# A change to a kernel

A Trainium2 kernel in raw Bass. Each change is traced through the code before it is run; then its result is given, and at the end why.

## The inputs

From the reference program:

~~~python
D_MODEL = 1024
BATCH = 1
SEQ = 256
DEPTH = 2
HEAD_DIM = 64
ROT_DIM = HEAD_DIM // 4
ROPE_THETA = 500000.0
Q_BLOCK = 128
NEG = -1e30
EPS = 1e-6
NSA_HEADS = 8
NSA_GROUPS = 2
NSA_REP = NSA_HEADS // NSA_GROUPS
CMP_LEN = 32
CMP_STRIDE = 16
CMP_HIDDEN = 256
SEL_LEN = 64
SEL_BLOCKS = 16
WINDOW = 512
DSA_HEADS = 8
IDX_HEADS = 8
IDX_DIM = 64
DSA_TOPK = 256
PEER_HEADS = 8
PEER_QDIM = 256
N_KEYS = 128
N_EXPERTS = N_KEYS * N_KEYS
PEER_HALF_TOPK = 16
PEER_TOPK = 16
PEER_TOKEN_BLOCK = 128
PLE_DIM = 256
MIX_A = NSA_HEADS * HEAD_DIM
MIX_B = DSA_HEADS * HEAD_DIM
IN_SIZES = (
    MIX_A,
    6 * NSA_GROUPS * HEAD_DIM,
    3 * NSA_HEADS,
    MIX_B,
    2 * HEAD_DIM,
    IDX_HEADS * IDX_DIM,
    IDX_DIM,
    IDX_HEADS,
    2 * D_MODEL,
)
IN_COLS = sum(IN_SIZES)
kernel_name = 'hybrid_nsa_dsa_peer_ple'
_drawn_inputs = setup_inputs
def setup_inputs(seed: int = 0) -> dict:
    key = jax.random.key(seed)
    ks = jax.random.split(key, 24)
    f32 = jnp.float32
    L = DEPTH
    def nrm(k, shape, scale):
        return jax.random.normal(k, shape, f32) * scale
    def gain(k, shape):
        return 1.0 + 0.05 * jax.random.normal(k, shape, f32)
    offset = jax.random.randint(ks[2], (BATCH, 1), 0, 1024, dtype=jnp.int32)
    positions = offset + jnp.arange(SEQ, dtype=jnp.int32)[None, :]
    return {
        'x': nrm(ks[0], (BATCH, SEQ, D_MODEL), 1.0),
        'p': nrm(ks[1], (DEPTH, BATCH, SEQ, PLE_DIM), 1.0),
        'positions': positions,
        'attn_norm': gain(ks[3], (L, D_MODEL)),
        'w_in': nrm(ks[4], (L, D_MODEL, IN_COLS), D_MODEL ** -0.5),
        'nsa_qk_gain': gain(ks[5], (L, 4, HEAD_DIM)),
        'cmp_pos': nrm(ks[6], (L, 2, CMP_LEN, HEAD_DIM), 0.1),
        'cmp_w1': nrm(ks[7], (L, 2, CMP_LEN * HEAD_DIM, CMP_HIDDEN), (CMP_LEN * HEAD_DIM) ** -0.5),
        'cmp_w2': nrm(ks[8], (L, 2, CMP_HIDDEN, HEAD_DIM), CMP_HIDDEN ** -0.5),
        'dsa_qk_gain': gain(ks[9], (L, 2, HEAD_DIM)),
        'w_branch_a': nrm(ks[10], (L, MIX_A, D_MODEL), MIX_A ** -0.5),
        'w_branch_b': nrm(ks[11], (L, MIX_B, D_MODEL), MIX_B ** -0.5),
        'w_out': nrm(ks[12], (L, D_MODEL, D_MODEL), 0.5 * D_MODEL ** -0.5),
        'ffn_norm': gain(ks[13], (L, D_MODEL)),
        'peer_wq': nrm(ks[14], (L, D_MODEL, PEER_HEADS * PEER_QDIM), D_MODEL ** -0.5),
        'peer_sub_keys': nrm(ks[15], (L, 2, N_KEYS, PEER_QDIM // 2), (PEER_QDIM // 2) ** -0.5),
        'peer_u': nrm(ks[16], (L, N_EXPERTS, D_MODEL), D_MODEL ** -0.5),
        'peer_v': nrm(ks[17], (L, N_EXPERTS, D_MODEL), PEER_HEADS ** -0.5),
        'ple_w': nrm(ks[18], (L, PLE_DIM, D_MODEL), PLE_DIM ** -0.5),
        'ple_gate_w': nrm(ks[19], (L, D_MODEL, D_MODEL), D_MODEL ** -0.5),
        'ple_norm': gain(ks[20], (L, D_MODEL)),
    }
def setup_inputs(seed=0):
    import zlib
    import numpy as np
    out = dict(_drawn_inputs(seed))
    spreads = {}
    factors = {'nsa_qk_gain': 3.166, 'dsa_qk_gain': 2.887}
    for name, (base, spread) in spreads.items():
        noise = np.random.default_rng([zlib.crc32(name.encode()), seed]).standard_normal(out[name].shape)
        drawn = base * np.exp(spread * noise) if base else spread * noise
        out[name] = jnp.asarray(drawn.astype(out[name].dtype))
    for name, factor in factors.items():
        out[name] = (out[name] * factor).astype(out[name].dtype)
    return out
~~~

## The kernel

This version passes the check below. Parts that the changes do not touch are left out, as marked.

~~~python
from contextlib import ExitStack
import concourse.bass as bass
from concourse import mybir
F32 = mybir.dt.float32
F32R = mybir.dt.float32r
BF16 = mybir.dt.bfloat16
I32 = mybir.dt.int32
U32 = mybir.dt.uint32
ALU = mybir.AluOpType
ACT = mybir.ActivationFunctionType
AX = mybir.AxisListType
P = 128
DEPTH, SEQ, D = 2, 256, 1024
NT = SEQ // P
NK = D // P
HD = 64
HEADS = 8
ROT2 = HD // 8
EPS = 1e-6
NEG = -1e30
GONE = -3e38
SCALE = HD ** -0.5
CMP_STRIDE, CMP_LEN, NCMP = 16, 32, 15
CP = 16
TOPK_ROUNDS = 64 // 8
PICKS = 16
NKEYS = 128
PLE = 256
C_NQ, C_KS, C_KW, C_DQ, C_KB, C_IQ, C_IK = 0, 512, 640, 768, 1280, 1344, 1856
C_VS, C_VW, C_CK, C_CV, C_VB, C_NG, C_IW = 1920, 2048, 2176, 2304, 2432, 2496, 2520
ROW = 2528
ROPE_SLOTS, NORM_SLOTS = 30, 21
ROW_BLOCKS = [(b * 512, min(512, ROW - b * 512)) for b in range((ROW + 511) // 512)]
BLK = 1024
B_ROW = 0
B_GATE = B_ROW + 4 * len(ROW_BLOCKS)
B_W1 = B_GATE + 16
B_BR = B_W1 + 8
B_OUT = B_BR + 8
B_WQ = B_OUT + 8
B_EXP = B_WQ + 16
NCHUNK = 128
B_PLEW = B_EXP + 2 * NCHUNK
B_PLEG = B_PLEW + 2
RING = 2
PAIRS = -(-(B_PLEG + 8) // 2)
PAIRS += -PAIRS % RING
ACT_HOTS = (1, 1)
BODY = 2
Q_GA, Q_GF, Q_GAIN, Q_CGAIN = 0, 8, 16, 16 + NORM_SLOTS * HD
Q_POS = Q_CGAIN + HD
Q_W2 = Q_POS + 32
Q_SUB = Q_W2 + 4 * HD
Q_END = Q_SUB + 2 * NKEYS
Q_PT = Q_END
Q_PLEN = Q_PT + 2 * SEQ
NPARAM = Q_PLEN + D
T_NQ, T_DQ, T_IQ, T_KS, T_KW, T_KB, T_IK = 0, 4, 8, 12, 14, 16, 17
T_SRC = [c + 128 * j for c in (C_NQ, C_DQ, C_IQ) for j in range(4)]
ITEMS = [(b, t, hf) for b in range(3) for t in range(NT) for hf in range(2)]
def build(nc, x_in, stream, params, positions, inv_freq, out):
    ctx = ExitStack()
    with ctx:
        def sb(name, shape, dt=F32):
            return ctx.enter_context(nc.sbuf_tensor(name, shape, dt))
        layer_sems = []
        def sem(name, cleared=True):
            s = ctx.enter_context(nc.semaphore(name))
            if cleared:
                layer_sems.append(s)
            return s
        ps = ctx.enter_context(nc.psum_tensor("ps", [P, 8, 512], F32))
        x = sb("x", [P, NT, D])
        hT = sb("hT", [P, NK, SEQ])
        hs = sb("hs", [P, 2, NK * SEQ], F32R)
        split = sb("split", [P, 2, 2, 2, BLK], F32R)
        wgt = sb("wgt", [P, 2, 2, SEQ], F32R)
        ring = sb("ring", [P, RING, 2, BLK])
        pT = sb("pT", [P, 2 * SEQ])
        ident = sb("ident", [P, P])
        iota = sb("iota", [P, P])
        causal = sb("causal", [P, SEQ])
        cmask = sb("cmask", [P, NT, CP])
# ... lines 84 to 97 left out
        G = big[:, :].rearrange("p (t i) -> p t i", t=SEQ)
        used = [0]
        def carve(n, *dims, **kw):
            a = big[:, used[0]:used[0] + n]
            used[0] += n
            assert used[0] <= SEQ * NKEYS
            return a.rearrange(*dims, **kw) if dims else a
# ... lines 105 to 110 left out
        Z = carve(2 * 16 * 2 * CP, "p (v j g n) -> p v j g n", v=2, j=16, g=2)
# ... lines 112 to 114 left out
        vcblk = carve(HEADS * HD, "p (h d) -> p h d", h=HEADS)
        kc = carve(HD)
        kcT = carve(2 * CP)
        relu = carve(HEADS * SEQ, "p (h s) -> p h s", h=HEADS)
        score = carve(NT * SEQ, "p (t s) -> p t s", t=NT)
        dmask = carve(NT * SEQ, "p (t s) -> p t s", t=NT)
        over = used[0]
        cdup = carve(NT * 4 * P, "p (t s c) -> p t s c", t=NT, s=4)
# ... lines 123 to 127 left out
        pc = carve(NT * P, "p (t c) -> p t c", t=NT)
# ... lines 129 to 145 left out
        which = carve(2 * NT * 128, "p (v t h k) -> p v t h k", v=2, t=NT, h=HEADS)
        whichf = carve(2 * NT * 128, "p (v t h k) -> p v t h k", v=2, t=NT, h=HEADS)
        picks = carve(3 * NT * 128, "p (v t h k) -> p v t h k", v=3, t=NT, h=HEADS)
        expo = carve(NT * 128, "p (t h k) -> p t h k", t=NT, h=HEADS)
# ... lines 150 to 163 left out
        sg = small[:, 92:140].rearrange("p (t s) -> p t s", t=NT)
# ... lines 165 to 170 left out
        csum = small[:, 352:368].rearrange("p (t h) -> p t h", t=NT)
        ccoef = small[:, 368:384].rearrange("p (t h) -> p t h", t=NT)
# ... lines 173 to 178 left out
        def bank(b, lo=0, hi=512):
            return ps[:, b, lo:hi]
# ... lines 181 to 186 left out
        pair_free = sem("pair_free", False)
# ... lines 188 to 198 left out
        row_ps = sem("row_ps")
        row_ready = sem("row_ready")
        mg_ps = sem("mg_ps")
        mg_ready = sem("mg_ready")
        cdup_ready = sem("cdup_ready")
        sg_ready = sem("sg_ready")
# ... lines 205 to 207 left out
        cmp_ps = sem("cmp_ps")
# ... lines 209 to 213 left out
        relu_ready = sem("relu_ready")
# ... lines 215 to 217 left out
        cs_exp = sem("cs_exp")
        pc_ready = sem("pc_ready")
        pcT_ps = sem("pcT_ps")
        pcT_ready = sem("pcT_ready")
        oc_ps = sem("oc_ps")
# ... lines 223 to 228 left out
        y_added = sem("y_added")
# ... lines 230 to 239 left out
        gexp_in = sem("gexp_in")
        gexp_out = sem("gexp_out")
# ... lines 242 to 246 left out
        g_ready = sem("g_ready")
        hs_ready = sem("hs_ready")
        hi_ready = sem("hi_ready")
        lo_ready = sem("lo_ready")
        plen_in = sem("plen_in")
        act_ps = sem("act_ps")
        act_ready = sem("act_ready")
# ... lines 254 to 259 left out
        ENGINES = 4
        block = ctx.enter_context(nc.Block())
        @block.sync
        def _(sp):
# ... lines 264 to 266 left out
            for s in range(RING):
                sp.dma_start(ring[:, s, :, :], stream[s]).then_inc(pair_full[s], 16)
            with sp.Fori(1, DEPTH * PAIRS // RING) as turn:
                for s in range(RING):
                    need = sp.snap(turn * RING + (s + 1 - RING))
                    src = sp.snap(turn * RING + s)
                    sp.wait_ge(pair_free, need)
                    sp.dma_start(ring[:, s, :, :],
                                 stream[bass.ds(src, 1)].rearrange("o p b c -> p (o b) c")).then_inc(pair_full[s], 16)
# ... lines 276 to 279 left out
        def _(g):
# ... lines 281 to 302 left out
            with g.Fori(0, DEPTH) as layer:
                for n, v in enumerate(rms_steps):
                    g.wait_ge(rms_in, n + 1)
                    flat = v if len(v.shape) == 2 else v.rearrange("p a b -> p (a b)")
                    g.tensor_tensor(flat, flat, minus_half[0:v.shape[0], 0:flat.shape[1]], ALU.pow).then_inc(rms_out, 1)
                g.drain().then_inc(layer_done, 1)
                g.wait_ge(layer_done, layer * ENGINES + ENGINES)
                g.sem_inc(layer_over, 1)
                for s in layer_sems:
# ... lines 312 to 314 left out
        def _(a):
# ... lines 316 to 320 left out
            def norm_squares():
                for t in range(NT):
                    a.activation(junk, x[:, t, :], ACT.Square, accum_out=ss[:, t:t + 1])
                    a.drain()
                a.drain().then_inc(squares, 1)
            def norm_hT(m, b0, gain):
                for j in range(4):
                    a.wait_ge(xT_ps, 4 * m + j + 1)
                    for k in (2 * j, 2 * j + 1):
                        src = bank(b0 + j, (k % 2) * SEQ, (k % 2 + 1) * SEQ)
                        ins = a.activation(hT[:, k, :], src, ACT.Copy,
                                           scale=1.0 if gain is None else par[:, gain + k:gain + k + 1])
                    ins.then_inc(hT_ready, 1)
            with a.Fori(0, DEPTH) as layer:
# ... lines 335 to 355 left out
                a.activation(hidT[:, :, :], bank(2, 0, 64).rearrange("p (f c) -> p f c", f=2),
                             ACT.Gelu_apprx_tanh).then_inc(hid_ready, 1)
                a.wait_ge(cmp_ps, 3)
                for half in range(2):
                    ins = a.activation(hidv[:, half, :].rearrange("p (g r n) -> p g r n", g=2, r=4),
# ... lines 361 to 363 left out
                for n in range(9):
                    a.wait_ge(qk_ps, n + 1)
                    a.activation(qkT[:, 2 * n:2 * n + 2, :], bank(4 + n % 4).rearrange("p (s t) -> p s t", s=2),
                                 ACT.Copy).then_inc(qk_ready, 1)
                for t in range(NT):
                    keys = (t + 1) * P
# ... lines 370 to 373 left out
                    for j in range(HEADS // per):
                        ins = a.activation(relu[:, j * per:(j + 1) * per, 0:keys],
                                           bank(2 * t + j).rearrange("p (h s) -> p h s", h=per), ACT.Relu, scale=SCALE)
                    ins.then_inc(relu_ready, 1)
                for t in range(NT):
                    a.wait_ge(cs_sub, t + 1)
                    a.activation(pc[:, t, :], pc[:, t, :], ACT.Exp, scale=SCALE).then_inc(cs_exp, 1)
                a.wait_ge(pcT_ps, 1)
                a.activation(relu[:, 0:1, :], bank(6, 0, 256).rearrange("p (h s) -> p h s", h=1),
                             ACT.Copy).then_inc(pcT_ready, 1)
                def exps(i):
                    _, t, _ = ITEMS[i]
                    a.wait_ge(sm_ready, i + 1)
                    if i >= 2:
                        a.wait_ge(pT_ps, i - 1)
                    for h in range(4):
                        ins = a.activation(prob[:, i % 2, h, 0:(t + 1) * P], sm[:, i % 2, h, 0:(t + 1) * P], ACT.Exp,
                                           scale=SCALE, bias=nmax[:, i, h:h + 1], accum_out=sums[:, i, h:h + 1])
                    a.drain().then_inc(prob_ready, 1)
                def copies(i):
                    _, t, _ = ITEMS[i]
                    a.wait_ge(pT_ps, i + 1)
                    if i >= 2:
                        a.wait_ge(o_ps, i - 1)
                    for b in range(t + 1):
                        ins = a.activation(probT[:, i % 2, b, :], bank(4 + b), ACT.Copy)
                    ins.then_inc(pT_ready, 1)
                for i in range(len(ITEMS)):
                    exps(i)
                    if i:
                        copies(i - 1)
                copies(len(ITEMS) - 1)
                for n in range(4):
                    a.wait_ge(yT_ps, n + 1)
                    a.activation(yT[:, n // 2, 2 * (n % 2):2 * (n % 2) + 2, :],
                                 bank(n).rearrange("p (k t) -> p k t", k=2), ACT.Copy).then_inc(yT_ready, 1)
                a.wait_ge(xn_ready, 2)
                norm_squares()
                norm_hT(1, 4, Q_GF)
                a.drain()
                a.activation(hs[:, 0, :], hT[:, :, :].rearrange("p k t -> p (k t)"), ACT.Copy).then_inc(hs_ready, 1)
                for n in range(8):
                    a.wait_ge(q_ps, n + 1)
                    a.activation(qPT[:, 2 * n:2 * n + 2, :], bank(n % 2).rearrange("p (c t) -> p c t", c=2),
                                 ACT.Copy).then_inc(q_ready, 1)
                    if n % 2:
                        for t in range(NT):
                            a.wait_ge(ks_ps, (n // 2) * 2 + t + 1)
                            a.activation(keyscore[:, t, 2 * n - 2:2 * n + 2, :],
                                         bank(2 + t).rearrange("p (c n) -> p c n", c=4), ACT.Copy).then_inc(ks_ready, 1)
                first_pair = B_EXP // 2
                turns = PAIRS // RING * 16
                def round_block(slot, blk):
                    a.activation(split[:, slot, blk, 0, :], ring[:, slot, blk, :], ACT.Copy).then_inc(hi_ready, 1)
                def gelu(j, acts, weights):
                    a.wait_ge(act_ps, acts)
                    a.wait_ge(wgt_ready, weights)
                    a.activation(act[:, j % 2, :], bank(4 + j % 2, 0, SEQ), ACT.Gelu_apprx_tanh).then_inc(act_ready, 1)
                for p, blks in ((first_pair, (0, 1)), (first_pair + 1, (0,))):
                    a.wait_ge(pair_full[p % RING], layer * turns + 16 * (p // RING + 1))
                    if p > first_pair:
                        a.wait_ge(gexp_in, 1)
                        a.activation(expo[:, :, :, :], expo[:, :, :, :], ACT.Exp).then_inc(gexp_out, 1)
                    for blk in blks:
                        round_block(p % RING, blk)
                a.wait_ge(pickT_ps, 1)
                a.activation(pickT[:, 0:2, :], bank(6).rearrange("p (v t) -> p v t", v=2), ACT.Copy).then_inc(pickT_ready, 1)
                a.activation(neg2[:, :], bank(6, SEQ, 2 * SEQ), ACT.Copy, scale=-1.0)
                a.activation(pickT[:, 2, :], bank(7, 0, SEQ), ACT.Copy).then_inc(pickT_ready, 1)
                a.drain()
                a.sem_inc(g_ready, 2)
                def hots(b, step, token):
                    a.wait_ge(g_ps, step + 1)
                    for j in range(4 - ACT_HOTS[b], 4):
                        a.activation(onehot2[:, b, j, :], iota[:, :], ACT.Abs, bias=neg2[:, token(j)])
                    a.drain()
                    for j in range(4 - ACT_HOTS[b], 4):
                        ins = a.activation(onehot2[:, b, j, :], onehot2[:, b, j, :], ACT.Relu, scale=-2.0,
                                           bias=pickT[:, 2, token(j)])
                    ins.then_inc(act_hot_ready, 1)
                def table(b, step, at):
                    a.wait_ge(g_ps, step + 3)
                    a.activation(big[:, at], bank(6 + b), ACT.Copy).then_inc(g_ready, 1)
                hots(0, 0, lambda j: slice(j, j + 1))
                with a.Fori(0, SEQ // 8 - 1) as i:
# ... lines 459 to 497 left out
        def _(v):
# ... lines 499 to 528 left out
            def rsqrt_mean(step, src, n):
                v.tensor_scalar(rms_steps[step], src, 1.0 / n, EPS, ALU.mult, ALU.add).then_inc(rms_in, 1)
                v.wait_ge(rms_out, step + 1)
            def norm_x(m):
                v.wait_ge(squares, m + 1)
                rsqrt_mean((0, 3, 5)[m], ss[:, :], D)
                for t in range(NT):
                    ins = v.tensor_scalar(xn[:, t, :], x[:, t, :], rstd[:, t:t + 1], None, ALU.mult)
                ins.then_inc(xn_ready, 1)
# ... lines 538 to 555 left out
            with v.Fori(0, DEPTH) as layer:
# ... lines 557 to 623 left out
                v.drain().then_inc(kc_ready, 1)
                v.wait_ge(cmp_ps, 5)
                v.tensor_copy(kcT, bank(3, 128, 128 + 2 * CP)).then_inc(kcT_ready, 1)
                for t in range(NT):
                    keys = (t + 1) * P
                    sc = score[:, t, 0:keys]
                    cm = causal[:, SEQ - keys:SEQ]
                    v.wait_ge(relu_ready, t + 1)
                    for h in range(HEADS):
                        v.scalar_tensor_tensor(sc, relu[:, h % 2 * 4 + h // 2, 0:keys], iwb[:, t, h:h + 1], cm if h == 0 else sc,
                                               ALU.mult, ALU.add)
                        v.drain()
                    v.drain().then_inc(relu_used, 1)
                for r in range(TOPK_ROUNDS):
                    for t in range(NT):
                        v.max(top8[:, t, :], score[:, t, 0:(t + 1) * P])
                    v.drain()
                    for t in range(NT):
                        v.match_replace(score[:, t, 0:(t + 1) * P], top8[:, t, :], score[:, t, 0:(t + 1) * P], GONE)
                    v.drain()
                for t in range(NT):
                    keys = (t + 1) * P
                    v.tensor_scalar(dmask[:, t, 0:keys], score[:, t, 0:keys], 0.5 * GONE, NEG, ALU.is_gt, ALU.mult)
                v.drain()
                for t in range(NT):
                    keys = (t + 1) * P
                    v.tensor_tensor(dmask[:, t, 0:keys], dmask[:, t, 0:keys], causal[:, SEQ - keys:SEQ], ALU.add)
                v.drain()
                v.wait_ge(cs_ps, 1)
                for t in range(NT):
                    pcv = pc[:, t, :].rearrange("p (h n) -> p h n", h=HEADS)
# ... lines 655 to 660 left out
                    v.drain()
                    v.tensor_tensor(pcv, pcv, cmax[:, t, :].unsqueeze(2).broadcast_to([P, HEADS, CP]), ALU.subtract)
                    v.drain().then_inc(cs_sub, 1)
                for t in range(NT):
                    pcv = pc[:, t, :].rearrange("p (h n) -> p h n", h=HEADS)
                    v.wait_ge(cs_exp, t + 1)
                    v.tensor_reduce(csum[:, t, :], pcv, AX.X, ALU.add)
                    v.drain()
                    v.reciprocal(ccoef[:, t, :], csum[:, t, :])
                    v.tensor_tensor(pcv, pcv, cmask[:, t, :].unsqueeze(1).broadcast_to([P, HEADS, CP]), ALU.mult)
                    v.drain()
                v.wait_ge(sg_ready, 1)
                v.tensor_tensor(ccoef[:, :, :], ccoef[:, :, :], sg[:, :, 0:8], ALU.mult)
                v.drain().then_inc(pc_ready, 1)
                for t in range(NT):
                    v.wait_ge(oc_ps, t + 1)
                    v.tensor_tensor(y[:, 0, t, :].rearrange("p (h d) -> p h d", h=HEADS),
                                    bank(t).rearrange("p (h d) -> p h d", h=HEADS),
                                    ccoef[:, t, :].unsqueeze(2).broadcast_to([P, HEADS, HD]), ALU.mult)
                v.drain().then_inc(y_added, 1)
                def masked(i):
                    b, t, _ = ITEMS[i]
                    keys = (t + 1) * P
                    mk = dmask[:, t, 0:keys] if b == 2 else causal[:, SEQ - keys:SEQ]
                    v.wait_ge(s_ps, i + 1)
                    if i >= 2:
                        v.wait_ge(prob_ready, i - 1)
                    for h in range(4):
                        src = bank(2 * (i % 2) + h % 2, (h // 2) * keys, (h // 2 + 1) * keys)
                        v.tensor_tensor_reduce(out=sm[:, i % 2, h, 0:keys], in0=src, in1=mk, scale=1.0, scalar=GONE,
                                               op0=ALU.add, op1=ALU.max, accum_out=maxes[:, i, h:h + 1])
                    v.drain()
                    v.tensor_scalar(nmax[:, i, :], maxes[:, i, :], -SCALE, None, ALU.mult)
                    v.drain().then_inc(sm_ready, 1)
                def weighted(i):
                    b, t, hf = ITEMS[i]
                    v.wait_ge(prob_ready, i + 1)
                    v.reciprocal(coef[:, i, :], sums[:, i, :])
                    v.drain()
                    if b < 2:
                        v.tensor_tensor(coef[:, i, :], coef[:, i, :],
                                        sg[:, t, 8 * (b + 1) + 4 * hf:8 * (b + 1) + 4 * hf + 4], ALU.mult)
                        v.drain()
                    v.wait_ge(o_ps, i + 1)
                    cf = coef[:, i, :].unsqueeze(2).broadcast_to([P, 4, HD])
                    src = bank(6 + i % 2, 0, 256).rearrange("p (h d) -> p h d", h=4)
                    if b == 2:
                        v.tensor_tensor(y[:, 1, t, 256 * hf:256 * hf + 256].rearrange("p (h d) -> p h d", h=4),
                                        src, cf, ALU.mult)
                    else:
                        v.tensor_tensor(o_tmp[:, 0:256].rearrange("p (h d) -> p h d", h=4), src, cf, ALU.mult)
                        v.drain()
                        v.tensor_tensor(y[:, 0, t, 256 * hf:256 * hf + 256], y[:, 0, t, 256 * hf:256 * hf + 256],
                                        o_tmp[:, 0:256], ALU.add)
                    v.drain().then_inc(y_added, 1)
                for i in range(len(ITEMS)):
                    masked(i)
                    if i >= 2:
                        weighted(i - 2)
                weighted(len(ITEMS) - 2)
                weighted(len(ITEMS) - 1)
                v.wait_ge(mg_ready, 8)
                for m in range(NK):
# ... lines 724 to 737 left out
                v.tensor_tensor(hs[:, 1, :], hT[:, :, :].rearrange("p k t -> p (k t)"), hs[:, 0, :].bitcast(F32),
                                ALU.subtract).then_inc(hs_ready, 1)
                shape = [P, 2, PICKS, PICKS]
                first_pair = B_EXP // 2
                def rest_of(slot, block):
                    return v.tensor_tensor(split[:, slot, block, 1, :], ring[:, slot, block, :],
                                           split[:, slot, block, 0, :].bitcast(F32), ALU.subtract)
                for g in range(HEADS // 2):
                    if g == HEADS // 2 - 1:
                        v.wait_ge(hi_ready, 2)
                        rest_of(first_pair % RING, 0)
                        rest_of(first_pair % RING, 1).then_inc(pair_free, 1)
                    v.wait_ge(ks_ready, NT * (g + 1))
                    both = [(t, c) for t in range(NT) for c in range(4 * g, 4 * g + 4)]
                    heads = [(t, h) for t in range(NT) for h in range(2 * g, 2 * g + 2)]
# ... lines 753 to 808 left out
                    for t in range(NT):
                        for s in range(2):
                            eq = (cand if s == 0 else candrest)[:, t, hs_, :].rearrange("p h (k j) -> p h k j", k=PICKS)
                            v.tensor_reduce(picks[:, s, t, hs_, :], eq, AX.X, ALU.add)
                v.wait_ge(gexp_out, 1)
                v.tensor_reduce(gsum[:, :, :], expo[:, :, :, :], AX.X, ALU.add)
                v.drain()
                v.reciprocal(grec[:, :, :], gsum[:, :, :])
                v.drain()
                v.tensor_tensor(picks[:, 2], expo[:, :, :, :],
                                grec[:, :, :].unsqueeze(3).broadcast_to([P, NT, HEADS, PICKS]), ALU.mult)
                v.drain().then_inc(picks_ready, 1)
                v.wait_ge(hi_ready, 3)
                rest_of((first_pair + 1) % RING, 0).then_inc(lo_ready, 1)
                v.sem_inc(wgt_ready, 2)
                v.wait_ge(pickT_ready, 2)
                with v.Fori(0, SEQ // 8) as i:
                    for b in range(2):
                        v.wait_ge(g_ps, i * 2 + (b + 1))
# ... lines 828 to 836 left out
                def weights(j, chunk, acts, used):
                    v.wait_ge(act_ready, acts)
                    v.tensor_tensor(act[:, j % 2, :], act[:, j % 2, :], G[:, :, chunk].squeeze(2), ALU.mult)
                    v.drain()
                    v.wait_ge(wgt_used, used)
                    v.tensor_copy(wgt[:, j % 2, 0, :], act[:, j % 2, :])
                    v.drain()
                    v.tensor_tensor(wgt[:, j % 2, 1, :], act[:, j % 2, :], wgt[:, j % 2, 0, :].bitcast(F32),
                                    ALU.subtract).then_inc(wgt_ready, 1)
                with v.Fori(0, NCHUNK // BODY - 1) as i:
                    for j in range(BODY):
# ... lines 848 to 878 left out
        def _(pe):
            pe.wait_ge(consts_pool, 1)
            pe.wait_ge(consts_dve, 1)
            with pe.Fori(0, DEPTH) as layer:
                turns = PAIRS // RING * 16
                def block_of(n):
                    return ring[:, (n // 2) % RING, n % 2, :]
                def arrive(n):
                    if n % 2 == 0:
                        p = n // 2
                        pe.wait_ge(pair_full[p % RING], layer * turns + 16 * (p // RING + 1))
                owed = [0]
                def settle(ins):
                    if owed[0]:
                        ins.then_inc(pair_free, owed[0])
                        owed[0] = 0
                def norm_T(m, b0):
                    pe.wait_ge(xn_ready, [1, 3, 5][m])
                    for j in range(4):
                        for k in (2 * j, 2 * j + 1):
                            for t in range(NT):
                                ins = pe.transpose(bank(b0 + j, (k % 2) * SEQ + t * P, (k % 2) * SEQ + t * P + P),
                                                   xn[:, t, k * P:(k + 1) * P], ident[:, :])
                                settle(ins)
                        ins.then_inc(xT_ps, 1)
                    pe.wait_ge(hT_ready, 4 * (m + 1))
                norm_T(0, 4)
                for cb, (c0, w) in enumerate(ROW_BLOCKS):
                    for t in range(NT):
                        n = cb * NT + t
                        if n >= 4:
                            pe.wait_ge(row_ready, n - 3)
                        for k in range(NK):
                            blk = B_ROW + 4 * cb + k // 2
                            if t == 0 and k % 2 == 0:
                                arrive(blk)
                            wv = block_of(blk).rearrange("p (k c) -> p k c", k=2)
                            ins = pe.matmul(bank(n % 4, 0, w), hT[:, k, t * P:(t + 1) * P], wv[:, k % 2, 0:w],
                                            start=(k == 0), stop=(k == NK - 1))
                            settle(ins)
                            if t == NT - 1 and k == 3:
                                ins.then_inc(pair_free, 1)
                        owed[0] += t == NT - 1
                        ins.then_inc(row_ps, 1)
                for c in range(16):
                    blk = B_GATE + c
                    arrive(blk)
                    if c % 2 == 0 and c >= 4:
                        pe.wait_ge(mg_ready, c // 2 - 1)
                    wv = block_of(blk).rearrange("p (k c) -> p k c", k=NK)
# ... lines 929 to 932 left out
                    if c % 2:
                        ins.then_inc(mg_ps, 1)
                        owed[0] += 1
                pe.wait_ge(cdup_ready, 1)
                for kv in range(2):
                    for gr in range(2):
                        for t in range(NT):
                            ins = pe.transpose(bank(kv, gr * SEQ + t * P, gr * SEQ + t * P + P),
                                               cdup[:, t, 2 * kv + gr, :], ident[:, :])
                            settle(ins)
                ins.then_inc(cmp_ps, 1)
                pe.wait_ge(rope_done, 1)
                def transposes(n):
                    if n >= 4:
                        pe.wait_ge(qk_ready, n - 3)
                    for s in (2 * n, 2 * n + 1):
                        for t in range(NT):
                            src = rows[:, t, T_SRC[s]:T_SRC[s] + P] if s < T_KS else kdup[:, t, s - T_KS, :]
                            ins = pe.transpose(bank(4 + n % 4, (s % 2) * SEQ + t * P, (s % 2) * SEQ + t * P + P),
                                               src, ident[:, :])
                            settle(ins)
                    ins.then_inc(qk_ps, 1)
# ... lines 955 to 984 left out
                def side(h):
                    return (h % 2) * HD
# ... lines 987 to 1003 left out
                                        qkT[lo:lo + HD, T_NQ + h // 2, t * P:(t + 1) * P],
                                        kcT[lo:lo + HD, gr * CP:(gr + 1) * CP], start=True, stop=True)
                ins.then_inc(cs_ps, 1)
                pe.wait_ge(pc_ready, 1)
                for t in range(NT):
                    ins = pe.transpose(bank(6, t * P, t * P + P), pc[:, t, :], ident[:, :])
                ins.then_inc(pcT_ps, 1)
                pe.wait_ge(pcT_ready, 1)
                pe.wait_ge(relu_ready, 2)
                for t in range(NT):
                    pe.matmul(bank(t), relu[:, 0, t * P:(t + 1) * P], vcblk[:, :, :].rearrange("p h d -> p (h d)"),
                              start=True, stop=True).then_inc(oc_ps, 1)
                pe.wait_ge(y_added, 1)
                def scores(i):
                    b, t, hf = ITEMS[i]
                    keys = (t + 1) * P
                    if i >= 2:
                        pe.wait_ge(sm_ready, i - 1)
                    for j in range(4):
                        h = 4 * hf + j
                        lo = side(h)
                        q = (T_DQ if b == 2 else T_NQ) + h // 2
                        k = (T_KS + h // 4, T_KW + h // 4, T_KB)[b]
                        ins = pe.matmul(bank(2 * (i % 2) + j % 2, (j // 2) * keys, (j // 2 + 1) * keys),
                                        qkT[lo:lo + HD, q, t * P:(t + 1) * P], qkT[lo:lo + HD, k, 0:keys],
                                        start=True, stop=True)
                    ins.then_inc(s_ps, 1)
                def prob_T(i):
                    _, t, _ = ITEMS[i]
                    pe.wait_ge(prob_ready, i + 1)
                    if i >= 1:
                        pe.wait_ge(pT_ready, i)
                    for b in range(t + 1):
                        for j in range(4):
                            ins = pe.transpose(bank(4 + b, j * P, (j + 1) * P), prob[:, i % 2, j, b * P:(b + 1) * P],
                                               ident[:, :])
                    ins.then_inc(pT_ps, 1)
                def outputs(i):
                    b, t, hf = ITEMS[i]
                    pe.wait_ge(pT_ready, i + 1)
                    if i >= 2:
                        pe.wait_ge(y_added, i)
                    for j in range(4):
                        col = (C_VS + (4 * hf + j) // 4 * HD, C_VW + (4 * hf + j) // 4 * HD, C_VB)[b]
                        for kb in range(t + 1):
                            ins = pe.matmul(bank(6 + i % 2, j * HD, (j + 1) * HD),
                                            probT[:, i % 2, kb, j * P:(j + 1) * P], rows[:, kb, col:col + HD],
                                            start=(kb == 0), stop=(kb == t))
                    ins.then_inc(o_ps, 1)
                n_items = len(ITEMS)
                scores(0)
                for i in range(n_items):
                    if i + 1 < n_items:
                        scores(i + 1)
                    prob_T(i)
                    if i:
                        outputs(i - 1)
                outputs(n_items - 1)
                pe.wait_ge(y_added, n_items + 1)
                for n in range(4):
                    m = n // 2
# ... lines 1065 to 1132 left out
                PASSES = ((0, 0), (0, 1), (1, 0))
                def pre_act(b, slot, block):
                    for k in range(NK):
                        for n, (s_, m) in enumerate(PASSES):
                            ins = pe.matmul(bank(4 + b, 0, SEQ), split[:, slot, block, s_, k * P:(k + 1) * P],
                                            hs[:, m, k * SEQ:(k + 1) * SEQ], start=(k == 0 and n == 0),
                                            stop=(k == NK - 1 and n == 2))
                    return ins
# ... lines 1141 to 1162 left out
                def product(b, slot, block, last=False):
                    for n in range(4):
                        t = n // 2
                        for s_, m in PASSES:
                            ins = pe.matmul(bank(n), wgt[:, b, s_, t * P:(t + 1) * P],
                                            split[:, slot, block, m, (n % 2) * 512:(n % 2) * 512 + 512],
                                            start=False, stop=last and s_ == 1, skip_group_check=True)
                    return ins
                def chunk(i, j):
                    slot = (first_pair + 1 + j) % RING
                    pe.wait_ge(lo_ready, i * BODY + (j + 1))
                    pe.wait_ge(wgt_ready, i * BODY + (j + 3))
                    product(j % 2, slot, 0).then_inc(wgt_used, 1)
                    pe.wait_ge(pair_free, layer * PAIRS + (i * BODY + (first_pair + j + 2)))
                    return slot
# ... lines 1178 to 1206 left out
        for cb, (c0, w) in enumerate(ROW_BLOCKS):
            v = b[B_ROW + 4 * cb:B_ROW + 4 * cb + 4].reshape(4, P, 2, 512)
            v[:, :, :, :w] = rows[:, :, :, c0:c0 + w].transpose(0, 2, 1, 3)
        def columns(w):
            return w.reshape(NK, P, -1, P).transpose(2, 1, 0, 3).reshape(-1, P, BLK)
# ... lines 1212 to 1244 left out
def kernel(**inputs):
# ... lines 1246 to 1252 left out
    for gr in range(2):
# ... lines 1254 to 1263 left out
    args = [nc.dram_tensor(n, a.shape, mybir.dt.from_np(a.dtype), kind="ExternalInput").ap() for n, a in arrays.items()]
    o = nc.dram_tensor("out_0", (1, SEQ, D), F32, kind="ExternalOutput").ap()
# ... lines 1266 to 1269 left out
~~~

## The check

Each version is built for the chip and then run in the instruction-level simulator with its race detector on. The run must end, and the outputs must be finite and agree with the reference within bounds. A version can fail by a data race, a semaphore race, a deadlock, NaN or inf, wrong values, a read of memory that it has not written, or a refusal by the build. The simulator fills memory that was never written with NaN and refuses most reads of bytes that still belong to an earlier tile.

## Change 1, to the kernel above

~~~diff
--- before.py
+++ after.py
@@ -247,6 +247,7 @@
         g_ready = sem("g_ready")
         hs_ready = sem("hs_ready")
         hi_ready = sem("hi_ready")
+        v0_rest = sem("v0_rest")
         lo_ready = sem("lo_ready")
         plen_in = sem("plen_in")
         act_ps = sem("act_ps")
@@ -305,6 +306,17 @@
                     g.wait_ge(rms_in, n + 1)
                     flat = v if len(v.shape) == 2 else v.rearrange("p a b -> p (a b)")
                     g.tensor_tensor(flat, flat, minus_half[0:v.shape[0], 0:flat.shape[1]], ALU.pow).then_inc(rms_out, 1)
+                    if n == 3:
+                        first_pair = B_EXP // 2
+                        g.wait_ge(hi_ready, 2)
+                        for p, blk, done in ((0, 0, None), (0, 1, pair_free), (1, 0, v0_rest)):
+                            slot = (first_pair + p) % RING
+                            if p:
+                                g.wait_ge(hi_ready, 3)
+                            ins = g.tensor_tensor(split[:, slot, blk, 1, :], ring[:, slot, blk, :],
+                                                  split[:, slot, blk, 0, :].bitcast(F32), ALU.subtract)
+                            if done:
+                                ins.then_inc(done, 1)
                 g.drain().then_inc(layer_done, 1)
                 g.wait_ge(layer_done, layer * ENGINES + ENGINES)
                 g.sem_inc(layer_over, 1)
@@ -378,9 +390,6 @@
                 for t in range(NT):
                     a.wait_ge(cs_sub, t + 1)
                     a.activation(pc[:, t, :], pc[:, t, :], ACT.Exp, scale=SCALE).then_inc(cs_exp, 1)
-                a.wait_ge(pcT_ps, 1)
-                a.activation(relu[:, 0:1, :], bank(6, 0, 256).rearrange("p (h s) -> p h s", h=1),
-                             ACT.Copy).then_inc(pcT_ready, 1)
                 def exps(i):
                     _, t, _ = ITEMS[i]
                     a.wait_ge(sm_ready, i + 1)
@@ -400,6 +409,10 @@
                     ins.then_inc(pT_ready, 1)
                 for i in range(len(ITEMS)):
                     exps(i)
+                    if i == 0:
+                        a.wait_ge(pcT_ps, 1)
+                        a.activation(relu[:, 0:1, :], bank(6, 0, 256).rearrange("p (h s) -> p h s", h=1),
+                                     ACT.Copy).then_inc(pcT_ready, 1)
                     if i:
                         copies(i - 1)
                 copies(len(ITEMS) - 1)
@@ -431,11 +444,10 @@
                     a.activation(act[:, j % 2, :], bank(4 + j % 2, 0, SEQ), ACT.Gelu_apprx_tanh).then_inc(act_ready, 1)
                 for p, blks in ((first_pair, (0, 1)), (first_pair + 1, (0,))):
                     a.wait_ge(pair_full[p % RING], layer * turns + 16 * (p // RING + 1))
-                    if p > first_pair:
-                        a.wait_ge(gexp_in, 1)
-                        a.activation(expo[:, :, :, :], expo[:, :, :, :], ACT.Exp).then_inc(gexp_out, 1)
                     for blk in blks:
                         round_block(p % RING, blk)
+                a.wait_ge(gexp_in, 1)
+                a.activation(expo[:, :, :, :], expo[:, :, :, :], ACT.Exp).then_inc(gexp_out, 1)
                 a.wait_ge(pickT_ps, 1)
                 a.activation(pickT[:, 0:2, :], bank(6).rearrange("p (v t) -> p v t", v=2), ACT.Copy).then_inc(pickT_ready, 1)
                 a.activation(neg2[:, :], bank(6, SEQ, 2 * SEQ), ACT.Copy, scale=-1.0)
@@ -634,21 +646,22 @@
                                                ALU.mult, ALU.add)
                         v.drain()
                     v.drain().then_inc(relu_used, 1)
-                for r in range(TOPK_ROUNDS):
+                def topk_round():
                     for t in range(NT):
                         v.max(top8[:, t, :], score[:, t, 0:(t + 1) * P])
                     v.drain()
                     for t in range(NT):
                         v.match_replace(score[:, t, 0:(t + 1) * P], top8[:, t, :], score[:, t, 0:(t + 1) * P], GONE)
                     v.drain()
-                for t in range(NT):
-                    keys = (t + 1) * P
-                    v.tensor_scalar(dmask[:, t, 0:keys], score[:, t, 0:keys], 0.5 * GONE, NEG, ALU.is_gt, ALU.mult)
-                v.drain()
-                for t in range(NT):
-                    keys = (t + 1) * P
-                    v.tensor_tensor(dmask[:, t, 0:keys], dmask[:, t, 0:keys], causal[:, SEQ - keys:SEQ], ALU.add)
-                v.drain()
+                def dsa_mask():
+                    for t in range(NT):
+                        keys = (t + 1) * P
+                        v.tensor_scalar(dmask[:, t, 0:keys], score[:, t, 0:keys], 0.5 * GONE, NEG, ALU.is_gt, ALU.mult)
+                    v.drain()
+                    for t in range(NT):
+                        keys = (t + 1) * P
+                        v.tensor_tensor(dmask[:, t, 0:keys], dmask[:, t, 0:keys], causal[:, SEQ - keys:SEQ], ALU.add)
+                    v.drain()
                 v.wait_ge(cs_ps, 1)
                 for t in range(NT):
                     pcv = pc[:, t, :].rearrange("p (h n) -> p h n", h=HEADS)
@@ -661,23 +674,6 @@
                     v.drain()
                     v.tensor_tensor(pcv, pcv, cmax[:, t, :].unsqueeze(2).broadcast_to([P, HEADS, CP]), ALU.subtract)
                     v.drain().then_inc(cs_sub, 1)
-                for t in range(NT):
-                    pcv = pc[:, t, :].rearrange("p (h n) -> p h n", h=HEADS)
-                    v.wait_ge(cs_exp, t + 1)
-                    v.tensor_reduce(csum[:, t, :], pcv, AX.X, ALU.add)
-                    v.drain()
-                    v.reciprocal(ccoef[:, t, :], csum[:, t, :])
-                    v.tensor_tensor(pcv, pcv, cmask[:, t, :].unsqueeze(1).broadcast_to([P, HEADS, CP]), ALU.mult)
-                    v.drain()
-                v.wait_ge(sg_ready, 1)
-                v.tensor_tensor(ccoef[:, :, :], ccoef[:, :, :], sg[:, :, 0:8], ALU.mult)
-                v.drain().then_inc(pc_ready, 1)
-                for t in range(NT):
-                    v.wait_ge(oc_ps, t + 1)
-                    v.tensor_tensor(y[:, 0, t, :].rearrange("p (h d) -> p h d", h=HEADS),
-                                    bank(t).rearrange("p (h d) -> p h d", h=HEADS),
-                                    ccoef[:, t, :].unsqueeze(2).broadcast_to([P, HEADS, HD]), ALU.mult)
-                v.drain().then_inc(y_added, 1)
                 def masked(i):
                     b, t, _ = ITEMS[i]
                     keys = (t + 1) * P
@@ -713,10 +709,37 @@
                         v.tensor_tensor(y[:, 0, t, 256 * hf:256 * hf + 256], y[:, 0, t, 256 * hf:256 * hf + 256],
                                         o_tmp[:, 0:256], ALU.add)
                     v.drain().then_inc(y_added, 1)
+                def compressed_probs():
+                    for t in range(NT):
+                        pcv = pc[:, t, :].rearrange("p (h n) -> p h n", h=HEADS)
+                        v.wait_ge(cs_exp, t + 1)
+                        v.tensor_reduce(csum[:, t, :], pcv, AX.X, ALU.add)
+                        v.drain()
+                        v.reciprocal(ccoef[:, t, :], csum[:, t, :])
+                        v.tensor_tensor(pcv, pcv, cmask[:, t, :].unsqueeze(1).broadcast_to([P, HEADS, CP]), ALU.mult)
+                        v.drain()
+                    v.wait_ge(sg_ready, 1)
+                    v.tensor_tensor(ccoef[:, :, :], ccoef[:, :, :], sg[:, :, 0:8], ALU.mult)
+                    v.drain().then_inc(pc_ready, 1)
+                def compressed_out():
+                    for t in range(NT):
+                        v.wait_ge(oc_ps, t + 1)
+                        v.tensor_tensor(y[:, 0, t, :].rearrange("p (h d) -> p h d", h=HEADS),
+                                        bank(4 + t).rearrange("p (h d) -> p h d", h=HEADS),
+                                        ccoef[:, t, :].unsqueeze(2).broadcast_to([P, HEADS, HD]), ALU.mult)
+                    v.drain().then_inc(y_added, 1)
                 for i in range(len(ITEMS)):
+                    if i == TOPK_ROUNDS:
+                        dsa_mask()
                     masked(i)
+                    if i == 0:
+                        compressed_probs()
+                    if i == 1:
+                        compressed_out()
                     if i >= 2:
                         weighted(i - 2)
+                    if i < TOPK_ROUNDS:
+                        topk_round()
                 weighted(len(ITEMS) - 2)
                 weighted(len(ITEMS) - 1)
                 v.wait_ge(mg_ready, 8)
@@ -743,10 +766,6 @@
                     return v.tensor_tensor(split[:, slot, block, 1, :], ring[:, slot, block, :],
                                            split[:, slot, block, 0, :].bitcast(F32), ALU.subtract)
                 for g in range(HEADS // 2):
-                    if g == HEADS // 2 - 1:
-                        v.wait_ge(hi_ready, 2)
-                        rest_of(first_pair % RING, 0)
-                        rest_of(first_pair % RING, 1).then_inc(pair_free, 1)
                     v.wait_ge(ks_ready, NT * (g + 1))
                     both = [(t, c) for t in range(NT) for c in range(4 * g, 4 * g + 4)]
                     heads = [(t, h) for t in range(NT) for h in range(2 * g, 2 * g + 2)]
@@ -818,9 +837,9 @@
                 v.tensor_tensor(picks[:, 2], expo[:, :, :, :],
                                 grec[:, :, :].unsqueeze(3).broadcast_to([P, NT, HEADS, PICKS]), ALU.mult)
                 v.drain().then_inc(picks_ready, 1)
-                v.wait_ge(hi_ready, 3)
-                rest_of((first_pair + 1) % RING, 0).then_inc(lo_ready, 1)
                 v.sem_inc(wgt_ready, 2)
+                v.wait_ge(v0_rest, 1)
+                v.sem_inc(lo_ready, 1)
                 v.wait_ge(pickT_ready, 2)
                 with v.Fori(0, SEQ // 8) as i:
                     for b in range(2):
@@ -904,24 +923,33 @@
                     pe.wait_ge(hT_ready, 4 * (m + 1))
                 norm_T(0, 4)
                 for cb, (c0, w) in enumerate(ROW_BLOCKS):
-                    for t in range(NT):
-                        n = cb * NT + t
-                        if n >= 4:
-                            pe.wait_ge(row_ready, n - 3)
-                        for k in range(NK):
-                            blk = B_ROW + 4 * cb + k // 2
-                            if t == 0 and k % 2 == 0:
-                                arrive(blk)
-                            wv = block_of(blk).rearrange("p (k c) -> p k c", k=2)
-                            ins = pe.matmul(bank(n % 4, 0, w), hT[:, k, t * P:(t + 1) * P], wv[:, k % 2, 0:w],
-                                            start=(k == 0), stop=(k == NK - 1))
-                            settle(ins)
-                            if t == NT - 1 and k == 3:
-                                ins.then_inc(pair_free, 1)
-                        owed[0] += t == NT - 1
-                        ins.then_inc(row_ps, 1)
+                    for half in range(2):
+                        arrive(B_ROW + 4 * cb + 2 * half)
+                        for t in range(NT):
+                            n = cb * NT + t
+                            if n >= 4 and half == 0:
+                                pe.wait_ge(row_ready, n - 3)
+                            for k in range(4 * half, 4 * half + 4):
+                                wv = block_of(B_ROW + 4 * cb + k // 2).rearrange("p (k c) -> p k c", k=2)
+                                ins = pe.matmul(bank(n % 4, 0, w), hT[:, k, t * P:(t + 1) * P], wv[:, k % 2, 0:w],
+                                                start=(k == 0), stop=(k == NK - 1))
+                                settle(ins)
+                            if half == 1:
+                                ins.then_inc(row_ps, 1)
+                        owed[0] += 1
+                def raw_T():
+                    pe.wait_ge(cdup_ready, 1)
+                    for kv in range(2):
+                        for gr in range(2):
+                            for t in range(NT):
+                                ins = pe.transpose(bank(kv, gr * SEQ + t * P, gr * SEQ + t * P + P),
+                                                   cdup[:, t, 2 * kv + gr, :], ident[:, :])
+                                settle(ins)
+                    ins.then_inc(cmp_ps, 1)
                 for c in range(16):
                     blk = B_GATE + c
+                    if c == 2:
+                        raw_T()
                     arrive(blk)
                     if c % 2 == 0 and c >= 4:
                         pe.wait_ge(mg_ready, c // 2 - 1)
@@ -933,14 +961,6 @@
                     if c % 2:
                         ins.then_inc(mg_ps, 1)
                         owed[0] += 1
-                pe.wait_ge(cdup_ready, 1)
-                for kv in range(2):
-                    for gr in range(2):
-                        for t in range(NT):
-                            ins = pe.transpose(bank(kv, gr * SEQ + t * P, gr * SEQ + t * P + P),
-                                               cdup[:, t, 2 * kv + gr, :], ident[:, :])
-                            settle(ins)
-                ins.then_inc(cmp_ps, 1)
                 pe.wait_ge(rope_done, 1)
                 def transposes(n):
                     if n >= 4:
@@ -1004,16 +1024,6 @@
                                         qkT[lo:lo + HD, T_NQ + h // 2, t * P:(t + 1) * P],
                                         kcT[lo:lo + HD, gr * CP:(gr + 1) * CP], start=True, stop=True)
                 ins.then_inc(cs_ps, 1)
-                pe.wait_ge(pc_ready, 1)
-                for t in range(NT):
-                    ins = pe.transpose(bank(6, t * P, t * P + P), pc[:, t, :], ident[:, :])
-                ins.then_inc(pcT_ps, 1)
-                pe.wait_ge(pcT_ready, 1)
-                pe.wait_ge(relu_ready, 2)
-                for t in range(NT):
-                    pe.matmul(bank(t), relu[:, 0, t * P:(t + 1) * P], vcblk[:, :, :].rearrange("p h d -> p (h d)"),
-                              start=True, stop=True).then_inc(oc_ps, 1)
-                pe.wait_ge(y_added, 1)
                 def scores(i):
                     b, t, hf = ITEMS[i]
                     keys = (t + 1) * P
@@ -1031,6 +1041,8 @@
                 def prob_T(i):
                     _, t, _ = ITEMS[i]
                     pe.wait_ge(prob_ready, i + 1)
+                    if i == 0:
+                        pe.wait_ge(y_added, 1)
                     if i >= 1:
                         pe.wait_ge(pT_ready, i)
                     for b in range(t + 1):
@@ -1051,7 +1063,16 @@
                                             start=(kb == 0), stop=(kb == t))
                     ins.then_inc(o_ps, 1)
                 n_items = len(ITEMS)
+                pe.wait_ge(relu_ready, 2)
                 scores(0)
+                pe.wait_ge(pc_ready, 1)
+                for t in range(NT):
+                    ins = pe.transpose(bank(6, t * P, t * P + P), pc[:, t, :], ident[:, :])
+                ins.then_inc(pcT_ps, 1)
+                pe.wait_ge(pcT_ready, 1)
+                for t in range(NT):
+                    pe.matmul(bank(4 + t), relu[:, 0, t * P:(t + 1) * P], vcblk[:, :, :].rearrange("p h d -> p (h d)"),
+                              start=True, stop=True).then_inc(oc_ps, 1)
                 for i in range(n_items):
                     if i + 1 < n_items:
                         scores(i + 1)
~~~

### Trace

1. The hunks, in order.
   - `v0_rest` is added through `sem(...)`, so it joins `layer_sems`.
   - Pool: after power step `n == 3`, three subtractions fill `split[:, slot, blk, 1, :]` and increment `pair_free` and `v0_rest`.
   - ACT: the `relu[:, 0:1, :]` copy from bank 6 moves behind `exps(0)`; the `expo` Exp moves behind both rounding turns.
   - DVE: top-k and the mask become functions spread over the items; the compressed branch is split around `masked(0)` and `masked(1)`, reading banks 4 and 5 instead of 0 and 1.
   - DVE: `rest_of` for the first three blocks goes; `lo_ready` becomes a `sem_inc` after a wait on `v0_rest`.
   - PE: the row projection is looped by half, `raw_T` runs at `c == 2`, and the compressed work follows `scores(0)`.

2. Row projection. There are five column blocks, so n runs 0 to 9, and blocks 0 to 19 are pairs 0 to 9. For cb=0, half 0 arrives at pair 0 and uses k=0..3 (blocks 0, 1); half 1 arrives at pair 1 and uses k=4..7 (blocks 2, 3). Banks 0 and 1 hold two open accumulations, one bank each, so neither start clears the other's bits. `row_ps` rises at t=0, then t=1. For cb=4, n=8 and 9 wait for `row_ready` 5 and 6 before banks 0 and 1.

3. Does holding `owed[0]` across `arrive` starve the ring? At `arrive` of pair p+1, pair p is owed and `pair_free` is p. The load of pair p+1 needs (p+1)+1-2 = p. The load can proceed. The next half's first matmul then pays the debt, after the last reader of pair p.

4. `raw_T` at c=2. Blocks 20 and 21 are pair 10; after c=1 one pair is owed, and the first transpose settles it. PE matmuls complete in order, so the free is safe. The transposes use banks 0 and 1, whose row results n=8 and 9 must have been evacuated, and `cdup_ready` is waited as before. Could `cdup_ready` need more than `mg_ps` 1? The writer of `cdup` and the ACT gate loop are left out; the gate banks are left out too. The printed gate code waits on `mg_ready` only from c=4. This place stays unproved, without a printed contradiction.

5. Start of attention. PE waits for `relu_ready` 2, then `scores(0)` writes banks 0 and 1. The Relu activations read `bank(2 * t + j)`, at most 0 to 5, and `relu_ready` 2 covers them. The bank of the compressed scores is among the omitted lines. DVE reads those scores before `masked(0)`, but PE could write earlier; only an allocation in banks 0 or 1 would hurt, and it is not shown.

6. Is there a circular wait? DVE issues `cs_sub` 2, then `masked(0)` on `s_ps` 1, giving `sm_ready` 1. ACT has done both compressed Exps, takes `exps(0)`, then waits for `pcT_ps` 1. DVE's `compressed_probs` meets `cs_exp` 2 and gives `pc_ready`. PE transposes into bank 6, ACT copies, PE fills banks 4 and 5 and raises `oc_ps` to 2. PE issues `scores(1)`; DVE runs round 0, `masked(1)` on `s_ps` 2, then `compressed_out`, giving `y_added` 1. `prob_T(0)` has `prob_ready` 1 and `y_added` 1. No engine waits on a later step of its own successor.

7. PSUM in that stretch. Banks 4 and 5 were last read by ACT for relu, closed by `relu_ready` 2. The earlier q/k copies precede relu on ACT. After the compressed output, `prob_T(0)` rewrites bank 4 only behind `pe.wait_ge(y_added, 1)`, which follows a drain after DVE's reads of 4 and 5. Bank 6 is rewritten by `outputs(0)` only after PE has seen `pcT_ready`. `relu[:, 0]` is overwritten after DVE's index sums, since `pc_ready` follows them.

8. Counts. For i=2, `weighted(0)` waits for `o_ps` 1 and makes `y_added` 2; `outputs(2)` needs 2 for bank 6. For the last, `outputs(11)` needs 11, reached by the compressed increment and `weighted(0)` to `weighted(9)`. DVE reaches `weighted(9)` at i=11, after `masked(11)`, whose `s_ps` 12 comes from `scores(11)` during PE's i=10 turn. The final PE wait is 13, which equals 1+12.

9. Top-k. TOPK_ROUNDS is 8; rounds follow items 0 to 7. `dsa_mask()` runs at i=8, the first item with b=2, so each mask read follows all eight rounds. Every round has drains between max, replacement and the next use. `score` and `dmask` are carved below `over`; `pc` comes from the same running carve. The placement of `top8` and the attention buffers is omitted.

10. Pool residuals. first_pair is 38: slots 0, 0 and 1. ACT rounds blocks (0,0), (0,1), then (1,0), giving `hi_ready` 1, 2, 3. Pool waits 2 for the first two and 3 for the last. The operands are two SBUF inputs and an SBUF output, so the Trainium skill's ban on GpSimd in PSUM is not touched. Each partition stays on its own core. The F32R output and bitcast input match the DVE form that was used.

11. Can Pool stall forever after step 3? It sits before power step 4. ACT waits for pair 39 before the gated Exp, as the old loop also did, and `hi_ready` no longer depends on `gexp_in`. Steps 0, 3 and 5 are printed as block norms; the user of step 4 is not printed, but the printed path from step 3 to `hi_ready` has no power step.

12. Who orders `pair_free`? Pool's increment for pair 38 follows `hi_ready` 2, which ACT issues after `ks_ps` 8: the same predecessor the removed DVE increment had. Pool finishes its second subtraction after the first on every core, so the ring slot is free of both readers. The next DVE work waits for `v0_rest`, later in Pool's queue, so increments from that work come after.

13. `lo_ready` 1. The old value promised three residual blocks; the new `sem_inc` follows `v.wait_ge(v0_rest, 1)`, and Pool's third completion follows the other two. PE's `lo_ready` wait therefore still covers all three. The clear at layer end follows Pool's own work and the four-engine `layer_done` wait, so the next layer's `v0_rest` starts at zero. On ACT, moving the `expo` Exp after rounding keeps its wait on `gexp_in`, and DVE still waits for `gexp_out`.

14. Weighing: the riskiest new access is the compressed result in banks 4 and 5 beside the probability transposes, closed by `pe.wait_ge(y_added, 1)` in `prob_T(0)`. The remaining doubt is the early `cdup_ready` wait and unprinted bank choices. No printed line yields a failure, so a pass is forecast.

Verdict before the run: it passes the check (chance of passing: 77 in 100).

### Result

The version passed the check.

## Why change 1 passed

A near version failed with a semaphore race:

~~~text
SemaphoreRace: DVE (I-1719) increments semaphore 170:lo_ready from 1 to 2 and is not ordered after PE (I-2947)'s wait for it >= 1, which can be met by Pool (I-126) (incremented it to 1) and also by this update: on hardware the wait may pass after either.
~~~

From that version to this one:

~~~diff
--- before.py
+++ after.py
@@ -248,4 +248,5 @@
         hs_ready = sem("hs_ready")
         hi_ready = sem("hi_ready")
+        v0_rest = sem("v0_rest")
         lo_ready = sem("lo_ready")
         plen_in = sem("plen_in")
@@ -309,5 +310,5 @@
                         first_pair = B_EXP // 2
                         g.wait_ge(hi_ready, 2)
-                        for p, blk, done in ((0, 0, None), (0, 1, pair_free), (1, 0, lo_ready)):
+                        for p, blk, done in ((0, 0, None), (0, 1, pair_free), (1, 0, v0_rest)):
                             slot = (first_pair + p) % RING
                             if p:
@@ -838,4 +839,6 @@
                 v.drain().then_inc(picks_ready, 1)
                 v.sem_inc(wgt_ready, 2)
+                v.wait_ge(v0_rest, 1)
+                v.sem_inc(lo_ready, 1)
                 v.wait_ge(pickT_ready, 2)
                 with v.Fori(0, SEQ // 8) as i:
~~~

`lo_ready` could most easily have broken. PE waits for it with `pe.wait_ge(lo_ready, i * BODY + (j + 1))`, so the wait for 1 must mean that the first residual blocks in `split` are done. Pool now computes those blocks, while DVE's later work raises the same semaphore from 1 to 2.

In the near version Pool's third subtraction incremented `lo_ready` itself. The message says that PE's wait for >= 1 can be met by Pool (I-126) and also by DVE (I-1719), whose update is not ordered after that wait. If DVE's increment landed first, PE could pass before Pool's block was written. The message says only that the wait may pass after either on hardware; the wrong read itself was not run.

Here Pool signals `v0_rest` instead, and DVE does `v.wait_ge(v0_rest, 1)` and then `v.sem_inc(lo_ready, 1)`. The first increment therefore follows Pool's result, and DVE's later increment follows it in DVE's own stream. Only the first can meet the wait for 1. `v0_rest` itself has one printed increment and one printed wait per layer, and `sem("v0_rest")` puts it among the semaphores cleared each layer.

The rule comes from the message: a wait must not be open to an increment that it does not count, that can help to meet it in place of one it counts, and that is ordered neither after the wait nor after the increments it counts. The later DVE increment is among the left-out lines; the message shows that it exists.

The trace in hindsight. Step 13 came nearest. It shows that `lo_ready` follows `v0_rest` and so covers the three blocks, but it tests only the data. It never asks which engines increment `lo_ready`, although PE waits for values above 1 and so later increments must exist. That second incrementer is what the near version failed on. Step 12 asks the ordering question for `pair_free` alone, and step 14 names banks 4 and 5 as the riskiest access.

Recounted: first_pair 38, slots 0, 0 and 1, `hi_ready` 1 to 3, final `y_added` 13.

Steps 4, 5, 9 and 11 rest partly on left-out lines. The pass settles, in the simulator, the early `cdup_ready` wait, the compressed-score bank and the unseen user of power step 4.

To carry over. When work moves to another engine, check every semaphore it signals for increments left on the old engine: a wait that either engine's unordered increment can meet is a race, and a private semaphore relayed by the old engine restores the order.
